# A change to a kernel

A Trainium2 kernel in raw Bass. Each change is traced through the code before it is run; then its result is given, and at the end why.

## The inputs

From the reference program:

~~~python
D_MODEL = 1024
BATCH = 1
SEQ = 256
DEPTH = 2
N_MIXERS = 2
N_HEADS = 16
HEAD_DIM = D_MODEL // N_HEADS
BLOCK_Q = 128
POOL_WINDOWS = (2, 4, 8, 16)
N_POOL_GROUPS = len(POOL_WINDOWS)
POOL_GROUP = D_MODEL // N_POOL_GROUPS
D_FF = 2816
PLE_DIM = 256
EPS = 1e-6
CHUNK = 64
Q_BLOCK = 128
ROPE_THETA = 10000.0
LN_EPS = 1e-5
RMS_EPS = 1e-6
DN_ALPHA = (2 * DEPTH) ** 0.25
DN_BETA = (8 * DEPTH) ** -0.25
N_MLA = (DEPTH + 1) // 2
N_DSA = DEPTH // 2
MLA_HEADS = 8
MLA_NOPE = 128
MLA_ROPE = 64
MLA_V = 128
MLA_Q_RANK = 384
MLA_KV_RANK = 256
MLA_IN = MLA_Q_RANK + MLA_KV_RANK + MLA_ROPE
DSA_HEADS = 8
DSA_HEAD_DIM = D_MODEL // DSA_HEADS
IDX_HEADS = 8
IDX_DIM = 64
DSA_TOPK_MAX = 256
DSA_HD = DSA_HEADS * DSA_HEAD_DIM
DSA_IN = 3 * DSA_HD + IDX_HEADS * IDX_DIM + IDX_DIM + IDX_HEADS
PEER_HEADS = 8
PEER_NKEYS = 128
PEER_EXPERTS = PEER_NKEYS * PEER_NKEYS
PEER_QDIM = 256
PEER_TOPK = 16
PEER_TOK_BLOCK = 128
_drawn_inputs = setup_inputs
def setup_inputs(seed=0):
    out = dict(first_inputs(seed))
    for name, value in second_inputs(seed + 1).items():
        if name != "x":
            out[name + "_2"] = value
    return out
def setup_inputs(seed=0):
    import zlib
    import numpy as np
    out = dict(_drawn_inputs(seed))
    spreads = {}
    factors = {'q_norm': 3.008,
     'k_norm': 3.19,
     'norm_ple': 3.528,
     'mla_q_norm_2': 8.0,
     'mla_kv_norm_2': 8.0}
    for name, (base, spread) in spreads.items():
        noise = np.random.default_rng([zlib.crc32(name.encode()), seed]).standard_normal(out[name].shape)
        drawn = base * np.exp(spread * noise) if base else spread * noise
        out[name] = __import__('jax').numpy.asarray(drawn.astype(out[name].dtype))
    for name, factor in factors.items():
        out[name] = (out[name] * factor).astype(out[name].dtype)
    return out
~~~

## The kernel

This version passes the check below. Parts that the changes do not touch are left out, as marked.

~~~python
import numpy as np
from contextlib import ExitStack, contextmanager
import concourse.bass as bass
from concourse import mybir
F32 = mybir.dt.float32
F32R = mybir.dt.float32r
U32 = mybir.dt.uint32
ALU = mybir.AluOpType
ACT = mybir.ActivationFunctionType
AX_X = mybir.AxisListType.X
P = 128
D = 1024
T = 256
TB = T // P
HALVES = 2
PARTS = TB * HALVES
KD = D // P
# ... lines 18 to 28 left out
NK = 128
K16 = 16
UNIT = 1024
RAW, SPLIT = 6, 4
# ... lines 33 to 39 left out
IDENT, IOTA, HALF, ONE, QG, KG, G_MLA = 0, 128, 256, 257, 258, 259, 260
G_NORM = 265
# ... lines 42 to 49 left out
A_XN, A_SQ = 28672, 30720
# ... lines 51 to 79 left out
    at = 0
    for part, count in unit_plan():
# ... lines 82 to 92 left out
    for at in FFN_AT:
# ... lines 94 to 99 left out
PER_FFN = sum(RELAY_PLAN)
# ... lines 101 to 114 left out
    at = 0
# ... lines 116 to 133 left out
class Tally:
    def __init__(self, eng, start=()):
        self.eng, self.at, self.step, self.i = eng, dict(start), {}, None
    def value(self, sem):
        v = self.at.get(sem.name, 0)
        return v if self.i is None else v + self.step.get(sem.name, 0) * self.i
    def after(self, sem, n=1):
        self.at[sem.name] = self.at.get(sem.name, 0) + n
        return self.value(sem)
    skip = after
    @contextmanager
    def loop(self, turns, steps):
        base = dict(self.at)
        self.step = {s.name: n for s, n in steps}
        with self.eng.Fori(0, turns) as i:
            self.i = i
            yield i
        for name in set(self.at) | set(self.step):
            grew = self.at.get(name, 0) - base.get(name, 0)
            assert grew == self.step.get(name, 0), (name, grew, self.step.get(name, 0))
            self.at[name] = base.get(name, 0) + grew * turns
        self.i, self.step = None, {}
def program(nc, stream, x_in_dram, consts, stickc, poolc, scalec, ropec, lnc, subkeys, out):
    with ExitStack() as ctx:
# ... lines 158 to 168 left out
        act_hi, act_lo = act_both[:, 0], act_both[:, 1]
# ... lines 170 to 175 left out
        def sem(name):
            return ctx.enter_context(nc.semaphore(name))
# ... lines 178 to 180 left out
        small = sb("small", [P, 96])
# ... lines 182 to 186 left out
        ps = ctx.enter_context(nc.psum_tensor("ps", [P, 8, 512], F32))
# ... lines 188 to 191 left out
        x_in = [sem(f"x_in{b}") for b in range(TB)]
        consts_in, stick_in, pool_in, rope_in, ln_in, subkeys_in = (
# ... lines 194 to 199 stand in the diff
        stat_ready = sem("stat_ready")
        mean_ready = sem("mean_ready")
        part_done = sem("part_done")
        var_ready = sem("var_ready")
        rstd_ready = sem("rstd_ready")
        scale_ready = sem("scale_ready")
        rows_ready = sem("rows_ready")
# ... lines 207 to 212 left out
        sum_ready = sem("sum_ready")
        silu_done = sem("silu_done")
        h_ready = sem("h_ready")
# ... lines 216 to 265 left out
        ident = cst[:, IDENT:IDENT + P]
        iota = cst[:, IOTA:IOTA + P]
        def area(at, n):
            return arena[:, at:at + n]
        def tok(at, n):
            return area(at, TB * n).rearrange("p (b n) -> p b n", b=TB)
        def blk(at, n, w=T):
            return area(at, n * w).rearrange("p (k t) -> p k t", k=n)
        def acc(s, n=D):
            return ps[:, 4 * s:4 * s + 4, :].rearrange("p (b h) c -> p b (h c)", b=TB)[:, :, 0:n]
        sq = tok(A_SQ, D)
        xT = blk(A_XN, KD)
# ... lines 278 to 283 stand in the diff
        keep = arena[:, :].rearrange("p (c t) -> p c t", t=T)
        stay, logw = blk(A_STAY, HEADS, PAIR), blk(A_LOGW, HEADS, PAIR)
# ... lines 286 to 289 left out
        neg_tri, neg_ones = area(A_TERMS, P), area(A_TERMS + P, P)
        neg_mask = area(A_TERMS + 2 * P, P)
# ... lines 292 to 311 left out
        gate_cells = nc.dram_tensor("gate_cells", [NK * NK * T, 1], F32)
        token = sb("token", [P, TB])
        cell, experts = hot[:, 0, :].bitcast(U32), hot[:, 1, :]
        both_rows = nc.dram_tensor("both_rows", [NK * NK, 2 * D], F32)
# ... lines 316 to 318 left out
        def half(h):
            return slice(D // HALVES * h, D // HALVES * h + D // HALVES)
# ... lines 321 to 327 left out
        def _(sp):
            for b in range(TB):
                sp.dma_start(x[:, b, :], x_in_dram[P * b:P * b + P, :]).then_inc(x_in[b], 16)
# ... lines 331 to 359 left out
            sp.wait_ge(x_ready, PARTS * 4 * DEPTH + TB * 2 * DEPTH)
# ... lines 361 to 363 left out
        def _(pool):
            t = Tally(pool)
            pool.wait_ge(consts_in, 16)
            def power(src, dst, n, ready=rstd_ready):
                pool.wait_ge(var_ready, t.after(var_ready))
                pool.tensor_tensor(small[:, dst:dst + n], small[:, src:src + n],
                                   cst[:, HALF:HALF + 1].broadcast_to([P, n]), ALU.pow).then_inc(ready, 1)
            def norm(ready=rstd_ready):
                for b in range(TB):
                    power(b, 16 + b, 1, ready)
            def x_changed(n=PARTS):
                pool.wait_ge(x_ready, t.after(x_ready, n))
            def relay(f):
                first = f * PER_FFN
                def load(n):
                    s = (first + n) % RELAY_IN
                    if n >= RELAY_IN:
                        pool.wait_ge(relay_turned, first + n - RELAY_IN + 1)
# ... lines 382 to 385 left out
                for n in range(PER_FFN):
                    s = (first + n) % RELAY_OUT
                    pool.wait_ge(relay_turned, first + n + 1)
                    for a in range(4):
                        rows = both_rows[P * (first + n):P * (first + n) + P, T * a:T * a + T]
# ... lines 391 to 413 left out
            def load_gates(copies):
                rows = gate_cells.rearrange("(c i t) o -> c i (t o)", c=NK, i=NK)
                for b in range(TB):
                    pool.wait_ge(scattered[b], 16 * PICKS // TB)
                for c in range(NK):
                    if c >= GATE_RING:
                        pool.wait_ge(weighted, c - GATE_RING + 1)
                    pool.dma_start(hot[:, c % GATE_RING, :], rows[c]).then_inc(gates_in[c % GATE_RING], 16)
# ... lines 422 to 442 left out
            for i in range(DEPTH):
# ... lines 444 to 448 left out
                if i == 0:
                    pool.dma_start(area(A_STICKC, STICK_COLS), stickc).then_inc(stick_in, 16)
                else:
                    pool.dma_start(area(A_POOLC, 2048), poolc).then_inc(pool_in, 16)
                    pool.dma_start(area(A_SCALE, D), scalec).then_inc(pool_in, 16)
# ... lines 454 to 464 left out
            for i in range(DEPTH):
                at = M_ROPE if i == 0 else S_ROPE
                pool.dma_start(area(at, ROPE_COLS), ropec).then_inc(rope_in, 16)
# ... lines 468 to 475 left out
                pool.dma_start(area(E_SK, 2048), subkeys[i]).then_inc(subkeys_in, 16)
# ... lines 477 to 489 left out
        def _(act):
# ... lines 491 to 495 left out
            def split(n=1):
                for _ in range(n):
                    u = units[0]
                    units[0] += 1
                    act.wait_ge(landed[u % RAW], t.after(landed[u % RAW], 16))
                    free = t.after(unit_used)
                    if u >= SPLIT:
                        act.wait_ge(unit_used, free)
# ... lines 504 to 527 stand in the diff
                for b in range(4):
                    act.wait_ge(turned, t.after(turned))
                    for k in (2 * b, 2 * b + 1):
# ... lines 531 to 534 left out
                    act.activation(act_hi[:, 2 * b:2 * b + 2, :], xT[:, 2 * b:2 * b + 2, :],
                                   ACT.Copy).then_inc(turned_hi, 1)
# ... lines 537 to 544 left out
            def keep_turned(dst, banks, gain=1.0):
                for n, b in enumerate(banks):
                    act.wait_ge(turned, t.after(turned))
                    act.activation(dst[:, 512 * n:512 * n + 512], ps[:, b, :], ACT.Copy,
                                   scale=gain).then_inc(turned_kept, 1)
            def product_done():
                act.wait_ge(unit_used, t.value(unit_used))
            def keep_acc(dst, s, n=D, func=ACT.Copy, roots=0):
# ... lines 553 to 555 left out
                for b in range(TB):
                    scale = small[:, 16 + b:17 + b] if roots else 1.0
                    ins = act.activation(dst[:, b, :], acc(s, n)[:, b, :], func, scale=scale)
                ins.then_inc(acc_kept, 1)
# ... lines 560 to 591 stand in the diff
                def weights_of(p):
                    act.wait_ge(c_done, p + 1)
                    act.activation(logw[:, 2 * p:2 * p + 2, :], logit(p), ACT.Exp).then_inc(w_exp, 1)
                def output_high(p):
                    act.wait_ge(o_done, t.after(o_done))
                    act.activation(act_hi[:, p, :].rearrange("p (b q) -> p b q", b=TB), mixed(p),
                                   ACT.Copy).then_inc(o_hi, 1)
# ... lines 599 to 615 left out
            def heads_high(k, bank):
                act.wait_ge(o_done, t.after(o_done))
                act.activation(act_hi[:, k, :], ps[:, bank, 0:T], ACT.Copy).then_inc(o_hi, 1)
            def attention(sm_at, pt_at):
                sm, pT = blk(sm_at, H2, PAIR), blk(pt_at, H2, PAIR)
                for n in range(H2 + 2):
                    if n < H2:
                        act.wait_ge(max_ready, t.after(max_ready))
                        for b, (lo, hi) in enumerate(((0, P), (P, PAIR))):
                            ins = act.activation(sm[:, n, lo:hi], sm[:, n, lo:hi], ACT.Exp,
                                                 bias=stats[:, 2 * n + b:2 * n + b + 1],
                                                 accum_out=stats[:, 16 + 2 * n + b:17 + 2 * n + b])
                        ins.then_inc(e_done, 1)
                    if 1 <= n <= H2:
                        act.wait_ge(p_turned, t.after(p_turned))
                        act.activation(pT[:, n - 1, :], ps[:, 4 + (n - 1) % 2, 0:PAIR], ACT.Copy).then_inc(p_kept, 1)
                    if n >= 2:
                        heads_high(n - 2, 6 + n % 2)
            def layer_norm():
                for b in range(TB):
                    act.wait_ge(mean_ready, t.after(mean_ready))
                    act.activation(sq[:, b, :], x[:, b, :], ACT.Square,
                                   bias=small[:, 12 + b:13 + b],
                                   accum_out=small[:, 4 + b:5 + b]).then_inc(stat_ready, 1)
            def exp_gates(n, at):
                act.wait_ge(best_ready, t.after(best_ready))
                e = gates[:, at:at + K16]
                act.activation(e, e, ACT.Exp, bias=stats[:, n:n + 1],
                               accum_out=stats[:, 16 + n:17 + n]).then_inc(gates_exp, 1)
            def keep_query(u, used):
                act.wait_ge(unit_used, used + u + 1)
                act.activation(area(E_Q + T * u, T), ps[:, 4 + u % 2, 0:T], ACT.Copy).then_inc(query_kept, 1)
            def keep_scores(h):
                act.wait_ge(scores_done, t.after(scores_done))
                act.activation(area(E_S + 512 * h, 512), ps[:, 6 + h % 2, :], ACT.Copy).then_inc(score_kept, 1)
            def gathered():
# ... lines 652 to 684 left out
                for g in range(PAIRED_GROUPS, len(GROUPS)):
                    gelu(g)
                    if g == PAIRED_GROUPS:
# ... lines 688 to 694 stand in the diff
                    split(KD)
                    relayed(2 * i)
# ... lines 697 to 699 left out
                    keep_turned(area(A_QT, 2048), range(4), cst[:, QG:QG + 1])
                    split(KEY_TURN + 1)
                    keep_turned(area(A_KT, 2048), range(4), cst[:, KG:KG + 1])
# ... lines 703 to 707 left out
                else:
                    split(KD)
# ... lines 710 to 716 stand in the diff
                split(KD)
                relayed(2 * i + 1)
                product_done()
                act.wait_ge(scale_ready, TB * (2 * i + 2))
                for b in range(TB):
                    act.activation(sigma[:, b, :], acc(0)[:, b, :], ACT.Sigmoid,
                                   scale=small[:, 16 + b:17 + b]).then_inc(sigma_ready, 1)
            t.skip(x_ready, PARTS)
            for i in range(DEPTH):
                if i == 0:
                    turned_high()
# ... lines 728 to 730 left out
                if i == 0:
# ... lines 732 to 738 left out
                    for c, (lo, hi) in enumerate(((0, Q_RANK), (Q_RANK, Q_RANK + KV_RANK))):
                        for b in range(TB):
                            ins = act.activation(sq[:, b, lo:hi], c_tok[:, b, lo:hi], ACT.Square,
                                                 accum_out=small[:, 8 + 2 * c + b:9 + 2 * c + b])
                    ins.then_inc(stat_ready, 1)
# ... lines 744 to 770 left out
                else:
# ... lines 772 to 784 left out
                    act.activation(area(S_KIT, T), ps[:, 2, 0:T], ACT.Copy).then_inc(turned_kept, 1)
# ... lines 786 to 833 left out
                def chunk_high(c):
                    act.wait_ge(weighted, c + 1)
                    act.activation(act_hi[:, c % RING, :], keep[:, c, :], ACT.Copy).then_inc(eh_hi, 1)
# ... lines 837 to 845 left out
        def _(dve):
# ... lines 847 to 852 left out
            def split(n=1):
                for _ in range(n):
                    u = units[0]
                    units[0] += 1
                    dve.wait_ge(hi_done, t.after(hi_done))
                    dve.tensor_tensor(w_lo[:, u % RAW, :], raw[:, u % RAW, :],
                                      w_hi[:, u % SPLIT, :].bitcast(F32), ALU.subtract).then_inc(lo_done, 1)
            def product_done(pending=0):
                dve.wait_ge(unit_used, t.at[hi_done.name] + pending - SPLIT)
            def inverse_root(b, squares, eps):
# ... lines 863 to 879 stand in the diff
                                                act_hi[:, k, :].bitcast(F32), ALU.mult, ALU.subtract)
            def turned_ln():
                for b in range(4):
                    dve.wait_ge(turned_hi, t.after(turned_hi))
                    dve.tensor_tensor(act_lo[:, 2 * b:2 * b + 2, :], xT[:, 2 * b:2 * b + 2, :],
                                      act_hi[:, 2 * b:2 * b + 2, :].bitcast(F32), ALU.subtract).then_inc(act_ready, 1)
            def variance(b):
                dve.wait_ge(stat_ready, t.after(stat_ready, HALVES))
                at = 8 + HALVES * b
# ... lines 889 to 918 stand in the diff
                def relay(n):
                    dve.wait_ge(relay_in[n % RELAY_IN], 16 * (n // RELAY_IN + 1))
                    if n >= RELAY_OUT:
                        dve.wait_ge(relay_out[n % RELAY_OUT], 64 * (n // RELAY_OUT))
                    dve.transpose(area(A_RELAY_OUT + UNIT * (n % RELAY_OUT), UNIT)
                                  .rearrange("p (c k s) -> p c k s", c=4, k=KD),
                                  area(A_RELAY_IN + UNIT * (n % RELAY_IN), UNIT)
                                  .rearrange("p (k c r) -> p c k r", k=KD, c=4)).then_inc(relay_turned, 1)
                def relays(c):
# ... lines 928 to 938 stand in the diff
                    dve.tensor_tensor(prod[:, s, :], silu[:, s, :], gate_up_sum[:, s, T:2 * T],
                                      ALU.mult).then_inc(h_ready, 1)
                    if not last:
                        split()
                    dve.wait_ge(h_hi_ready, t.after(h_hi_ready))
# ... lines 944 to 958 stand in the diff
                flat = rows.rearrange("p b n -> p (b n)")
                sqf = sq.rearrange("p b n -> p (b n)")
                step(dve.tensor_tensor(sqf, flat, flat, ALU.mult))
                split()
                step(dve.tensor_reduce(small[:, 32:64], sqf.rearrange("p (h d) -> p h d", d=HD), AX_X, ALU.add))
                dve.tensor_scalar(small[:, 32:64], small[:, 32:64], scale, eps, ALU.mult,
                                  ALU.add).then_inc(var_ready, 1)
                split(4)
                dve.wait_ge(rstd_ready, t.after(rstd_ready))
                heads = flat.rearrange("p (h d) -> p h d", d=HD)
                dve.tensor_tensor(heads, heads, small[:, 64:96].unsqueeze(2).broadcast_to([P, 32, HD]),
                                  ALU.mult).then_inc(rows_ready, 1)
# ... lines 971 to 975 left out
            def stick_terms():
# ... lines 977 to 980 left out
                dve.tensor_scalar(neg_ones, area(A_STICKC + PAIR + P, P), -1.0, None, ALU.mult).then_inc(terms_ready, 1)
# ... lines 982 to 1055 left out
            def residual(b, h, c):
                step(dve.scalar_tensor_tensor(x[:, b, c], x[:, b, c], ALPHA, acc(0)[:, b, c], ALU.mult, ALU.add,
                                              accum_out=small[:, 8 + HALVES * b + h:9 + HALVES * b + h]))
            def mean(b):
                at = 8 + HALVES * b
                step(dve.tensor_tensor(small[:, at:at + 1], small[:, at:at + 1], small[:, at + 1:at + 2], ALU.add))
                dve.tensor_scalar(small[:, 12 + b:13 + b], small[:, at:at + 1], -1.0 / D, None,
                                  ALU.mult).then_inc(mean_ready, 1)
            def layer_norm(rows=False, pending=1):
# ... lines 1065 to 1071 stand in the diff
                dve.wait_ge(mean_ready, t.after(mean_ready, TB))
                for b in range(TB):
                    dve.wait_ge(stat_ready, t.after(stat_ready))
                    inverse_root(b, small[:, 4 + b:5 + b], LN_EPS)
                    for h in range(HALVES):
                        dve.tensor_scalar(x[:, b, half(h)], x[:, b, half(h)], small[:, 12 + b:13 + b],
                                          small[:, 16 + b:17 + b], ALU.add, ALU.mult).then_inc(rows_ready, 1)
            def finish_block(b, loaded, value):
                dve.wait_ge(loaded, value)
                xb = x[:, b, :]
                step(dve.tensor_tensor(xb, xb, ln_g, ALU.mult))
                dve.tensor_tensor(xb, xb, ln_b, ALU.add).then_inc(x_ready, 1)
            def finish_x():
                t.after(ln_in, 16)
                for b in range(TB):
                    finish_block(b, ln_in, t.value(ln_in))
# ... lines 1088 to 1094 stand in the diff
                    split(KD)
                    stick_terms()
                    head_norm(q_tok, 1.0, HD * EPS)
                    head_norm(k_tok, 1.0 / HD, EPS)
                    t.skip(acc_kept)
                    stick_breaking()
                    split(KD - 1)
                    for n in range(PARTS):
                        b, c = part(n, 1)
                        dve.tensor_tensor(x[:, b, c], acc(0)[:, b, c], x[:, b, c], ALU.add).then_inc(x_ready, 1)
                else:
                    split(KD)
                    t.skip(acc_kept)
                    turned_low()
                    dve.wait_ge(pool_in, t.after(pool_in, 32))
                    for n in range(PARTS):
# ... lines 1111 to 1122 stand in the diff
                    dve.tensor_tensor(x[:, b, c], sq[:, b, c], x[:, b, c], ALU.add).then_inc(x_ready, 1)
            for i in range(DEPTH):
                if i == 0:
                    turned_low()
# ... lines 1127 to 1131 left out
                if i == 0:
# ... lines 1133 to 1142 left out
                    dve.wait_ge(stat_ready, t.after(stat_ready))
# ... lines 1144 to 1146 left out
                    dve.wait_ge(rstd_ready, t.after(rstd_ready))
# ... lines 1148 to 1151 left out
                    ins.then_inc(rows_ready, 1)
# ... lines 1153 to 1159 left out
                    rope(heads_of(M_ROT, H2, ROPE), heads_of(M_QR, H2, ROPE), heads_of(M_RA, H2, ROPE),
                         heads_of(M_RB, H2, ROPE), tables, 32).then_inc(rows_ready, 1)
# ... lines 1162 to 1166 left out
                else:
# ... lines 1168 to 1179 left out
                    dve.tensor_copy(kid[:, :, IDX:P], kid[:, :, 0:IDX]).then_inc(rows_ready, 1)
                    split(KD)
                    dve.wait_ge(acc_kept, t.after(acc_kept))
                    rope(heads_of(S_QROT, H2, P), heads_of(A_Q, H2, P), heads_of(S_RA, H2, P),
                         heads_of(S_RB, H2, P), wide, 64).then_inc(rows_ready, 1)
# ... lines 1185 to 1206 left out
                    rope(heads_of(S_KROT, H2, P), heads_of(A_K, H2, P), heads_of(S_RA, H2, P),
                         heads_of(S_RB, H2, P), wide, 64).then_inc(rows_ready, 1)
# ... lines 1209 to 1287 left out
                def decode(n):
# ... lines 1289 to 1291 left out
                    for f in range(2):
                        half = eq[:, K16 * f:K16 * f + K16, :]
# ... lines 1294 to 1310 left out
                def merge(n, half):
                    mine, h, b = picks_of(n), n // TB, n % TB
                    first = slice(column(b), column(b) + K16 * h)
# ... lines 1314 to 1340 left out
                def rows_gathered():
# ... lines 1342 to 1346 left out
                    def dot(p, b):
                        dve.wait_ge(row_in[p % ROW_RING], 16 * (p // ROW_RING + 1))
                        dve.scalar_tensor_tensor(
                            row[:, p % ROW_RING, 0:D], row[:, p % ROW_RING, 0:D], 1.0, x_rows[:, b, :], ALU.mult, ALU.mult,
                            accum_out=dots[:, p:p + 1]).then_inc(dot_done, 1)
# ... lines 1352 to 1384 left out
                step(dve.scalar_tensor_tensor(pad[:, X_P1:X_P1 + P], ident, 1.0, iota, ALU.mult, ALU.mult,
                                              accum_out=token[:, 0:1]))
# ... lines 1387 to 1416 left out
        def _(pe):
# ... lines 1418 to 1431 left out
            def rows(set_, n_units, n=D, fresh=True, at=0, then={}, by_part=False, late=()):
# ... lines 1433 to 1447 left out
            def turn(blocks, bank):
                for n, src in enumerate(blocks):
                    for b in range(TB):
                        ins = pe.transpose(ps[:, bank, T * n + P * b:T * n + P * b + P], src[:, b, :], ident)
                ins.then_inc(turned, 1)
# ... lines 1453 to 1472 stand in the diff
                              start=True, stop=False, skip_group_check=True)
            def ffn():
                def features(bank, fresh=False):
                    s = unit()
                    for k in range(KD):
# ... lines 1478 to 1482 left out
                        ins = pe.matmul(ps[:, bank, T:2 * T], low, act_hi[:, k, :], start=False, stop=k == KD - 1,
                                        skip_group_check=True)
                    return ins
                def gate_up(s, fresh=False):
                    features(4 + 2 * s, fresh).then_inc(unit_used, 1)
                    features(5 + 2 * s).then_inc(unit_used, 1)
                def down(s, last=False):
                    pe.wait_ge(h_lo_ready, t.after(h_lo_ready))
                    slot = unit()
                    for b in range(TB):
                        lhs = h_hi[:, s, P * b:P * b + P], h_lo[:, s, P * b:P * b + P]
                        for h in range(HALVES):
                            ins = mm3(ps[:, 2 * b + h, :], lhs, w(slot, 512 * h, 512), False, last,
                                      skip_group_check=True)
                            if last and (b, h) != (TB - 1, HALVES - 1):
# ... lines 1498 to 1505 stand in the diff
                        gate_up(j % 2)
                        down(j % 2)
                t.skip(sum_ready, 2)
# ... lines 1509 to 1554 left out
            def attention(sm_at, pt_at, terms):
# ... lines 1556 to 1588 left out
                        scores(n + 3)
                t.skip(s_used, 4)
# ... lines 1591 to 1597 stand in the diff
                    def turn_keys():
                        pe.wait_ge(rows_ready, t.after(rows_ready))
                        pe.wait_ge(turned_kept, t.after(turned_kept, 4))
                        turn_rows(k_tok, range(4))
                    rows(0, KD)
                    rows(1, KD, fresh=False)
                    pe.wait_ge(acc_kept, t.after(acc_kept))
                    pe.wait_ge(rows_ready, t.after(rows_ready))
                    turn_rows(q_tok, range(4))
                    pe.wait_ge(acc_kept, t.after(acc_kept))
                    rows(1, KD, fresh=False, then={KEY_TURN: turn_keys})
                    stick_breaking()
                    rows(0, KD, fresh=False, by_part=True, late=(KD - 2, KD - 1))
                else:
# ... lines 1612 to 1625 left out
                    for b in range(TB):
                        for g in range(4):
                            dst = ps[:, 2 * b + g // 2, T * (g % 2):T * (g % 2) + T]
                            mm3(dst, a(2 * g, P * b, P), w(s0, T * g, T), True, False)
                            ins = mm3(dst, a(2 * g + 1, P * b, P), w(s1, T * g, T), False, True)
# ... lines 1631 to 1637 stand in the diff
                sp_, s0, s1 = unit(), unit(), unit()
                for b in range(TB):
                    for h in range(HALVES):
                        for n, s in enumerate((s0, s1)):
                            ins = mm3(ps[:, 4 + 2 * b + h, :], w(sp_, T * n + P * b, P), w(s, 512 * h, 512),
                                      n == 0, n == 1)
# ... lines 1644 to 1649 stand in the diff
                    pe.wait_ge(x_ready, t.after(x_ready, PARTS))
                    turn_by_halves(x)
                else:
                    norm(x)
                if i == 0:
                    c_tok, krd = tok(M_C, 704), tok(M_KRD, P)
                    rows(0, KD, 704)
                    pe.wait_ge(rows_ready, t.after(rows_ready))
# ... lines 1658 to 1686 left out
                    pe.wait_ge(rows_ready, t.after(rows_ready))
# ... lines 1688 to 1695 left out
                else:
                    qiT, kiT = blk(S_IT, 4), area(S_KIT, T)
                    def turn_indexer():
                        pe.wait_ge(acc_kept, t.after(acc_kept))
                        pe.wait_ge(rows_ready, t.after(rows_ready))
# ... lines 1701 to 1721 left out
                    pe.wait_ge(rows_ready, t.after(rows_ready))
                    turn_rows(tok(S_QROT, D), range(4))
                    pe.wait_ge(acc_kept, t.after(acc_kept))
                    pe.wait_ge(rows_ready, t.after(rows_ready))
# ... lines 1726 to 1832 left out
def _columns(w, chunk=P):
# ... lines 1834 to 1911 left out
def _shape_tables():
# ... lines 1913 to 1926 left out
    for at, dim in ((0, ROPE), (512, P)):
        inv = np.float32(10000.0) ** (-np.arange(0, dim, 2, dtype=np.float32) / np.float32(dim))
        ang = np.arange(T, dtype=np.float32)[:, None] * inv[None, :].astype(np.float32)
        half = dim // 2
# ... lines 1931 to 1933 left out
    chunk = np.arange(T) // 64
# ... lines 1935 to 1963 left out
~~~

## The check

Each version is built for the chip and then run in the instruction-level simulator with its race detector on. The run must end, and the outputs must be finite and agree with the reference within bounds. A version can fail by a data race, a semaphore race, a deadlock, NaN or inf, wrong values, a read of memory that it has not written, or a refusal by the build. The simulator fills memory that was never written with NaN and refuses most reads of bytes that still belong to an earlier tile.

## Change 1, to the kernel above

~~~diff
--- before.py
+++ after.py
@@ -194,6 +194,10 @@
             sem(n) for n in ("consts_in", "stick_in", "pool_in", "rope_in", "ln_in", "subkeys_in"))
         first_ln_in = sem("first_ln_in")
         act_step = sem("act_step")
+        gate_ready = sem("gate_ready")
+        roots_spread = sem("roots_spread")
+        roots_kept = sem("roots_kept")
+        half_roots = sem("half_roots")
         sigma_ready = sem("sigma_ready")
         dve_step = sem("dve_step")
         x_ready = sem("x_ready")
@@ -278,6 +282,7 @@
         q_tok, k_tok, v_tok = tok(A_Q, D), tok(A_K, D), tok(A_V, D)
         qT, kT = blk(A_QT, KD), blk(A_KT, KD)
         silu, prod = blk(A_FFN, 2), blk(A_FFN + 2 * T, 2)
+        spread = area(A_XN, T)
         gate_up_sum, gate_up_low = blk(A_FFN + 8 * T, 2, 2 * T), blk(A_FFN + 12 * T, 2, 2 * T)
         def two(a):
             return a.rearrange("p (n t) -> p n t", n=2)
@@ -504,24 +509,26 @@
                     act.activation(w_hi[:, u % SPLIT, :], raw[:, u % RAW, :], ACT.Copy).then_inc(hi_done, 1)
             def unit_steps(n):
                 return [(landed[s], 16 * n // RAW) for s in range(RAW)] + [(unit_used, n)]
-            def squares(first=False):
+            def square(b, h, first=False):
+                if first:
+                    act.wait_ge(x_in[b], 16)
+                else:
+                    act.wait_ge(x_ready, t.after(x_ready))
+                n = 8 + HALVES * b + h
+                act.activation(sq[:, b, half(h)], x[:, b, half(h)], ACT.Square,
+                               accum_out=small[:, n:n + 1]).then_inc(stat_ready, 1)
+            def squares():
                 for b in range(TB):
                     for h in range(HALVES):
-                        if first:
-                            act.wait_ge(x_in[b], 16)
-                        else:
-                            act.wait_ge(x_ready, t.after(x_ready))
-                        n = 8 + HALVES * b + h
-                        act.activation(sq[:, b, half(h)], x[:, b, half(h)], ACT.Square,
-                                       accum_out=small[:, n:n + 1]).then_inc(stat_ready, 1)
-            def turned_high(gain=None, banks=4):
-                for b in range(banks):
+                        square(b, h)
+            def turned_high(gain=None, banks=range(4), at=4):
+                for b in banks:
                     act.wait_ge(turned, t.after(turned))
                     if gain is None:
-                        ins = act.activation(act_hi[:, 2 * b:2 * b + 2, :], ps[:, 4 + b, :], ACT.Copy)
+                        ins = act.activation(act_hi[:, 2 * b:2 * b + 2, :], ps[:, at + b, :], ACT.Copy)
                     else:
                         for k in (2 * b, 2 * b + 1):
-                            ins = act.activation(act_hi[:, k, :], ps[:, 4 + b, (k % 2) * T:(k % 2) * T + T],
+                            ins = act.activation(act_hi[:, k, :], ps[:, at + b, (k % 2) * T:(k % 2) * T + T],
                                                  ACT.Copy, scale=cst[:, gain + k:gain + k + 1])
                     ins.then_inc(turned_hi, 1)
             def turned_ln(n):
@@ -560,32 +567,40 @@
             def relayed(f):
                 for s in range(RELAY_OUT):
                     act.wait_ge(relay_out[s], 64 * len(range(s, (f + 1) * PER_FFN, RELAY_OUT)))
-            def norm(g, pending, first=False):
-                squares(first)
-                split()
+            def early_norm(g, pending, first=False, at=4):
+                gain = G_NORM + KD * g
+                square(0, 0, first)
+                square(0, 1, first)
                 if first:
+                    split()
                     act.wait_ge(consts_in, 16)
-                turned_high(G_NORM + KD * g)
-                split(pending - 1)
+                turned_high(gain, range(2), at)
+                square(1, 0, first)
+                turned_high(gain, range(2, 4), at)
+                square(1, 1, first)
+                split(pending - first)
             def late_norm(g):
                 turned_high(G_NORM + KD * g)
                 split()
                 squares()
             def ffn():
-                def chunk(s, units_after=1, splits=3):
+                def chunk(s, units_after=1, splits=3, spread_roots=False):
                     act.wait_ge(unit_used, t.value(unit_used) + units_after)
                     act.activation(two(gate_up_low[:, s, :]), ps[:, 4 + 2 * s:6 + 2 * s, T:2 * T],
                                    ACT.Copy).then_inc(low_kept, 1)
                     split()
-                    act.wait_ge(sum_ready, t.after(sum_ready))
+                    if spread_roots:
+                        act.wait_ge(roots_spread, t.after(roots_spread))
+                        act.activation(spread, ps[:, 0, 0:T], ACT.Copy).then_inc(roots_kept, 1)
+                    act.wait_ge(gate_ready, t.after(gate_ready))
                     act.activation(silu[:, s, :], gate_up_sum[:, s, 0:T], ACT.Silu).then_inc(silu_done, 1)
                     split()
                     act.wait_ge(h_ready, t.after(h_ready))
                     act.activation(h_hi[:, s, :], prod[:, s, :], ACT.Copy).then_inc(h_hi_ready, 1)
                     split(splits - 2)
-                chunk(0, 2, 2)
+                chunk(0, 2, 2, True)
                 chunk(1, 2)
-                with t.loop(5, [(h_ready, 4), (sum_ready, 4)] + unit_steps(12)):
+                with t.loop(5, [(h_ready, 4), (gate_ready, 4)] + unit_steps(12)):
                     for j in range(4):
                         chunk(j % 2)
             def stick_breaking():
@@ -688,7 +703,7 @@
                         diagonals(g - 1)
                     diagonals(g)
             for i in range(DEPTH):
-                norm(4 * i, SPLIT if i == 0 else 3, i == 0)
+                early_norm(4 * i, SPLIT if i == 0 else 3, i == 0, 0 if i else 4)
                 ffn()
                 late_norm(4 * i + 1)
                 if i == 0:
@@ -710,7 +725,7 @@
                     relayed(2 * i)
                     keep_acc(q_tok, 0, roots=3)
                     turned_high()
-                norm(4 * i + 2, 1 + i)
+                early_norm(4 * i + 2, 1 + i)
                 ffn()
                 late_norm(4 * i + 3)
                 act.preload_act_table_set("sigmoid_and_others")
@@ -863,17 +878,17 @@
                 dve.tensor_scalar(small[:, b:b + 1], squares, 1.0 / D, eps, ALU.mult,
                                   ALU.add).then_inc(var_ready, 1)
                 dve.wait_ge(rstd_ready, t.after(rstd_ready))
-            def turned_low(gain=None):
+            def turned_low(gain=None, at=4):
                 for b in range(4):
                     dve.wait_ge(turned_hi, t.after(turned_hi))
                     if gain is None:
                         ins = dve.tensor_tensor(act_lo[:, 2 * b:2 * b + 2, :].rearrange("p k t -> p (k t)"),
-                                                ps[:, 4 + b, :],
+                                                ps[:, at + b, :],
                                                 act_hi[:, 2 * b:2 * b + 2, :].rearrange("p k t -> p (k t)").bitcast(F32),
                                                 ALU.subtract)
                     else:
                         for k in (2 * b, 2 * b + 1):
-                            ins = low_with_gain(k, ps[:, 4 + b, (k % 2) * T:(k % 2) * T + T], gain)
+                            ins = low_with_gain(k, ps[:, at + b, (k % 2) * T:(k % 2) * T + T], gain)
                     ins.then_inc(act_ready, 1)
             def low_with_gain(k, src, gain):
                 return dve.scalar_tensor_tensor(act_lo[:, k, :], src, cst[:, gain + k:gain + k + 1],
@@ -889,30 +904,24 @@
                 step(dve.tensor_tensor(small[:, at:at + 1], small[:, at:at + 1], small[:, at + 1:at + 2], ALU.add))
                 dve.tensor_scalar(small[:, b:b + 1], small[:, at:at + 1], 1.0 / D, EPS, ALU.mult,
                                   ALU.add).then_inc(var_ready, 1)
-            def norm(g, pending, first=False):
-                for b in range(TB):
-                    if b or first:
-                        variance(b)
-                    dve.wait_ge(rstd_ready, t.after(rstd_ready))
-                    for h in range(HALVES):
-                        dve.tensor_scalar(sq[:, b, half(h)], x[:, b, half(h)], small[:, 16 + b:17 + b], None,
-                                          ALU.mult).then_inc(rows_ready, 1)
+            def early_norm(g, pending, first=False, at=4):
                 if first:
                     dve.wait_ge(consts_in, 16)
                     split()
-                turned_low(G_NORM + KD * g)
-                split(pending - first)
+                turned_low(G_NORM + KD * g, at)
+                split()
+                for b in range(TB):
+                    variance(b)
+                split(pending - first - 1)
             def late_norm(g, pending):
                 turned_low(G_NORM + KD * g)
                 split(pending)
                 for b in range(TB):
                     variance(b)
-            def part(n, pending, root=True):
+            def part(n, pending):
                 if n < PARTS - 1:
                     dve.wait_ge(part_done, t.after(part_done))
                 else:
-                    if root:
-                        variance(0)
                     product_done(pending)
                 return n // HALVES, half(n % HALVES)
             def ffn():
@@ -928,11 +937,15 @@
                     for _ in range(RELAY_PLAN[c]):
                         relay(relayed[0])
                         relayed[0] += 1
-                def chunk(s, splits=3, last=False):
+                def chunk(s, splits=3, last=False, spread_roots=False):
                     dve.wait_ge(low_kept, t.after(low_kept))
                     dve.tensor_tensor(two(gate_up_sum[:, s, :]), ps[:, 4 + 2 * s:6 + 2 * s, 0:T],
                                       two(gate_up_low[:, s, :]), ALU.add).then_inc(sum_ready, 1)
                     dve.wait_ge(sum_ready, t.after(sum_ready))
+                    if spread_roots:
+                        dve.wait_ge(roots_kept, t.after(roots_kept))
+                    dve.tensor_tensor(gate_up_sum[:, s, 0:T], gate_up_sum[:, s, 0:T], spread,
+                                      ALU.mult).then_inc(gate_ready, 1)
                     if not last:
                         split()
                     dve.wait_ge(silu_done, t.after(silu_done))
@@ -944,15 +957,18 @@
                     dve.tensor_tensor(h_lo[:, s, :], prod[:, s, :], h_hi[:, s, :].bitcast(F32),
                                       ALU.subtract).then_inc(h_lo_ready, 1)
                     split(splits if last else splits - 2)
-                chunk(0, 2)
+                chunk(0, 2, spread_roots=True)
+                dve.wait_ge(rstd_ready, t.after(rstd_ready, TB))
+                dve.tensor_scalar(small[:, 20:22], small[:, 16:18], 0.5, None, ALU.mult).then_inc(half_roots, 1)
+                dve.wait_ge(half_roots, t.after(half_roots))
                 relays(0)
                 for c in range(1, FC - 1):
                     chunk(c % 2)
                     relays(c)
                 chunk(1, 2, True)
                 for n in range(PARTS):
-                    b, c = part(n, 2, False)
-                    dve.scalar_tensor_tensor(x[:, b, c], acc(0)[:, b, c], 0.5, x[:, b, c], ALU.mult,
+                    b, c = part(n, 2)
+                    dve.scalar_tensor_tensor(x[:, b, c], acc(0)[:, b, c], small[:, 20 + b:21 + b], x[:, b, c], ALU.mult,
                                              ALU.add).then_inc(x_ready, 1)
             def head_norm(rows, scale, eps):
                 dve.wait_ge(acc_kept, t.after(acc_kept))
@@ -1065,7 +1081,7 @@
                 if rows:
                     dve.wait_ge(up_used, PICKS)
                 for n in range(PARTS):
-                    b, c = (n // HALVES, half(n % HALVES)) if rows else part(n, pending, False)
+                    b, c = (n // HALVES, half(n % HALVES)) if rows else part(n, pending)
                     residual(b, n % HALVES, c)
                     if n % HALVES == HALVES - 1:
                         mean(b)
@@ -1088,7 +1104,7 @@
             step(dve.memset(zero[:, :].bitcast(F32), 0.0))
             dve.memset(hot[:, :, :], 0.0).then_inc(blank_ready, 1)
             for i in range(DEPTH):
-                norm(4 * i, SPLIT if i == 0 else 3, i == 0)
+                early_norm(4 * i, SPLIT if i == 0 else 3, i == 0, 0 if i else 4)
                 ffn()
                 late_norm(4 * i + 1, 2)
                 if i == 0:
@@ -1111,12 +1127,12 @@
                         b, c = part(n, 2)
                         step(dve.tensor_tensor(sq[:, b, c], acc(0)[:, b, c], area(A_SCALE, D)[:, c], ALU.mult))
                         dve.tensor_tensor(x[:, b, c], sq[:, b, c], x[:, b, c], ALU.add).then_inc(x_ready, 1)
-                norm(4 * i + 2, 1 + i)
+                early_norm(4 * i + 2, 1 + i)
                 ffn()
                 late_norm(4 * i + 3, 2)
                 split(KD)
                 for n in range(PARTS):
-                    b, c = part(n, 3, i == 0)
+                    b, c = part(n, 3)
                     if n % HALVES == 0:
                         dve.wait_ge(sigma_ready, t.after(sigma_ready))
                     step(dve.tensor_tensor(sq[:, b, c], acc(1)[:, b, c], sigma[:, b, c], ALU.mult))
@@ -1453,20 +1469,22 @@
             def turn_rows(src, banks):
                 for n, bank in enumerate(banks):
                     turn([src[:, :, P * k:P * k + P] for k in (2 * n, 2 * n + 1)], bank)
-            def turn_by_halves(src, ready=None, before=0):
+            def turn_by_halves(src, ready=None, before=0, loaded=None, at=4):
                 for b in range(TB):
+                    if loaded is not None:
+                        pe.wait_ge(loaded[b], 16)
                     for k in range(KD):
                         if ready is not None and k % (KD // HALVES) == 0:
                             pe.wait_ge(ready, before + HALVES * b + k // (KD // HALVES) + 1)
-                        ins = pe.transpose(ps[:, 4 + k // 2, T * (k % 2) + P * b:T * (k % 2) + P * b + P],
+                        ins = pe.transpose(ps[:, at + k // 2, T * (k % 2) + P * b:T * (k % 2) + P * b + P],
                                            src[:, b, P * k:P * k + P], ident)
                         if b == TB - 1 and k % 2:
                             ins.then_inc(turned, 1)
             def norm(src=sq):
                 turn_by_halves(src, rows_ready, t.value(rows_ready))
                 t.skip(rows_ready, PARTS)
-            def late_norm(changes):
-                turn_by_halves(x, x_ready, PARTS * (changes - 1))
+            def late_norm(changes, at=4):
+                turn_by_halves(x, x_ready, PARTS * (changes - 1), at=at)
             def open_acc():
                 for b in range(4):
                     pe.matmul(ps[:, b, :], zero[0:1, :], zero[0:1, :].unsqueeze(1).broadcast_to([1, 4, P]),
@@ -1498,8 +1516,14 @@
                                 ins.then_inc(part_done, 1)
                     ins.then_inc(unit_used, 1)
                 gate_up(0, True)
+                pe.wait_ge(rstd_ready, t.after(rstd_ready, TB))
+                for b in range(TB):
+                    root = small[:, 16 + b:17 + b].broadcast_to([P, P])
+                    ins = pe.matmul(ps[:, 0, P * b:P * b + P], root, ident, start=True, stop=True)
+                ins.then_inc(roots_spread, 1)
+                gate_up(1)
+                pe.wait_ge(roots_kept, t.after(roots_kept))
                 open_acc()
-                gate_up(1)
                 with t.loop(5, [(lo_done, 12), (h_lo_ready, 4), (sum_ready, 4)]):
                     for j in range(4):
                         pe.wait_ge(sum_ready, t.after(sum_ready))
@@ -1591,7 +1615,10 @@
                 pe.wait_ge(act_ready, t.after(act_ready, 2))
             pe.wait_ge(consts_in, 16)
             for i in range(DEPTH):
-                norm()
+                if i == 0:
+                    turn_by_halves(x, loaded=x_in)
+                else:
+                    late_norm(4 * i, 0)
                 ffn()
                 late_norm(4 * i + 1)
                 if i == 0:
@@ -1631,7 +1658,9 @@
                             if g % 2 and (b, g) != (TB - 1, 3):
                                 ins.then_inc(part_done, 1)
                     ins.then_inc(unit_used, 2)
-                norm()
+                late_norm(4 * i + 2)
+                if i == 0:
+                    t.skip(rstd_ready, 2)
                 ffn()
                 late_norm(4 * i + 3)
                 rows(0, KD)
@@ -1644,6 +1673,7 @@
                         if (b, h) != (TB - 1, HALVES - 1):
                             ins.then_inc(part_done, 1)
                 ins.then_inc(unit_used, 3)
+                pe.wait_ge(sigma_ready, t.after(sigma_ready, TB))
             t.skip(x_ready, PARTS * (4 * DEPTH - 1))
             for i in range(DEPTH):
                 if i == 0:
~~~

### Trace

1. The hunks in order.
- Semaphores `gate_ready`, `roots_spread`, `roots_kept`, `half_roots` are added.
- `spread = area(A_XN, T)` is arena columns 28672 to 28928.
- ACT: `squares` is split into `square`. `turned_high` takes an iterable `banks` and a base `at`. `norm` becomes `early_norm`. The ffn chunk gains the spread copy and waits on `gate_ready`.
- ACT calls: `at` is 0 for norm 4 and 4 elsewhere.
- DVE: `turned_low` takes `at`. `early_norm` computes both variances and no longer scales x. `part` loses `root`. Each chunk multiplies the gate by `spread`. `small[:, 20:22]` holds the half roots, and the last ffn update scales by them.
- PE: `turn_by_halves` takes `loaded` and `at`. `ffn` makes two root matmuls in bank 0 and opens the accumulator later. The calls change, with one `t.skip(rstd_ready, 2)` and one wait on `sigma_ready`.

2. Arithmetic. The transposed rows are now gain·x without the root r. The gate becomes r·g through `spread`, the up half stays without r, and the output factor is 0.5·r per token. So silu(rg)·u·W·0.5r equals the old 0.5·silu(rg)·(ru)·W. The hi/lo split is relative to the value, so the missing root costs no precision.

3. Does `spread` hold r along the free dimension? `root` is `small[:, 16 + b:17 + b].broadcast_to([P, P])` as the stationary operand and `ident` the moving one. Output [m, n] = Σp r[p]·ident[p, n] = r[n], on every partition. Block b lands in columns 128b to 128b+127, which is the token order used by `turn_by_halves`. Both operands are fp32 in SBUF and the output is 128 fp32 columns of one bank. The second `start=True` clears bits of bank 0, but the Trainium skill's PSUM page says data stays, so block 0 survives for ACT's read.

4. Bank 0 around those matmuls. In ffn 1 nothing used it earlier. In ffns 2 and 4 DVE read acc(0) for the x updates; PE waits for all four `x_ready` counts in `late_norm`. In ffn 3 it held transposes; PE waits `rstd_ready`, which follows `variance`, which follows all of DVE's `turned_low`. After them, `pe.wait_ge(roots_kept, ...)` precedes `open_acc()`, so the copy `ps[:, 0, 0:T]` is over before the bank is zeroed.

5. `rstd_ready` counts. Pool raises two per early norm and one per `head_norm`, two of those in i = 0. PE waits for 2, then skips 2 and waits for 6, then 8 and 10. DVE: 2, head norms 3 and 4, then 6, 8, 10. They agree. Pool's calls of `norm` are left out; the old DVE waits needed the same two per early norm.

6. `rows_ready`: DVE drops four increments per early norm and PE drops the matching `t.skip(rows_ready, PARTS)`. Later PE waits start from the head-norm count of 2 on both sides. No other engine's printed line waits on it.

7. `x_ready` on PE. `late_norm(4 * i, 0)` with i = 1 waits 13 to 16, the parts of the fourth change (ffn, mixer, ffn, gated update). `late_norm(4 * i + 2)` waits 5 to 8 for i = 0 and 21 to 24 for i = 1. Both match. For i = 0 the first turn waits `x_in[b]` at 16, raised by the loads of exactly x[:, b, :].

8. Could the transposes of norm 4 start over live PSUM? They begin when part (0, 0) is done, while DVE still reads acc(1) in banks 5 to 7. They go to banks 0 to 3. acc(0) was read there by the two Sigmoids, and `pe.wait_ge(sigma_ready, t.after(sigma_ready, TB))` closes that. `gate_up(0)` into banks 4 and 5 needs act_hi and act_lo; the wait stands in lines left out, while `act_ready` itself follows DVE's reads of acc(1). For norms 2 and 6 the target is banks 4 to 7, and DVE's remaining reads are in banks 0 to 3; the earlier contents were consumed to form the operands of PE's preceding product.

9. Order on ACT in `early_norm`: square(0,0), square(0,1), two banks, square(1,0), two banks, square(1,1). The first `turned` rises at b = 1, k = 1, after x_ready part 3, and the third after part 4. Neither depends on a later square, so no cycle. Bank reads follow `turned`, while PE is writing another bank.

10. `sq` is overwritten by `square(b, h)` while DVE may use it in the gated update. DVE's read `sq[:, b, c]` for the same part raises the `x_ready` waited for, and the other parts are disjoint.

11. Split totals. First norm: ACT 1 + 3 = 4, DVE 1 + 1 + 2 = 4. pending 1: ACT 1, DVE 1 + 0. pending 2: 2 and 2. pending 3: 3 and 3. So `product_done` gets the same counts as before. `variance` sits after one split, whose ACT partner follows square(1,1) only; nothing waits back on DVE's variance there.

12. Chunk 0 as a cycle test. PE: gate_up(0), `rstd_ready`, `roots_spread`, gate_up(1) with units 2 and 3 already split, then `roots_kept`. ACT: low copy, split, `roots_spread`, copy, `roots_kept`, `gate_ready`. DVE: sum, `roots_kept`, multiply, `gate_ready`, split, `silu_done`. Each wait has an earlier producer. DVE's own `rstd_ready` wait comes before `relays(0)`, and Pool's powers need only `var_ready`, already raised. Where Pool's relay calls stand is left out.

13. Loop counts. `gate_ready`: ACT 1 + 1 + 5·4 = 22; DVE one per chunk for FC chunks. A middle trip: PE overwrites bank 4 or 6 after `sum_ready`, whose DVE add already waited for ACT's `low_kept`. DVE's in-place gate write follows its own `sum_ready` wait, and the next sum in slot s follows `silu_done`.

14. `small[:, 16:18]` is next written by Pool after the late variance, which follows the ffn's `x_ready`; PE and DVE have read it by then. `small[:, 20:22]` is written before use, with a self wait on `half_roots`. Printed lines use no such columns otherwise.

15. Does anything else live in `spread`'s bytes during an ffn? `xT` shares them, but its printed uses are in `turned_ln`, called in the later stage. The relay, FFN and constant offsets are left out, so an overlap cannot be shown.

16. Signatures. Every printed `part` call has two arguments and every printed `turned_high` call leaves `banks` alone or passes a range. An integer `banks` in a left-out ACT line would stop the build; none is printed.

17. Weighing: no printed line fails. The riskiest new access is PE's transposing into banks 0 to 3 for norm 4, closed by the `sigma_ready` wait; the next is bank 0's reuse, closed by `roots_kept`. The remaining doubt is in unseen offsets and callers. The forecast is that the version passes.

Verdict before the run: it passes the check (chance of passing: 77 in 100).

### Result

The version passed the check. It also gave the right result on a Trainium2 chip.

## Why change 1 passed

A near version failed with a data race:

~~~text
PsumBankConflict: PSUM bank conflict (core 0): PE WRITE(ps) and the earlier DVE READ(ps) both use PSUM bank 5, partitions 0-31, and nothing orders them: the earlier instruction is DVE instruction #526 and engine PE is only synchronized with DVE instructions through #525.
Prior Instruction I-9055 : DVE TensorTensor wait:S[part_done]>=11 out=[dt.float32@arena_set+31232:[[32768, 128], [1, 512]]] in=[dt.float32@ps_set+2560:[[4096, 128], [1, 512]], dt.float32@arena_set+512:[[32768, 128], [1, 512]]] op=AluOpType.mult  update:S[dve_step]++1
[cut]
~~~

From that version to this one (the hunks that bear on the fault; 4 others are left out):

~~~diff
--- before.py
+++ after.py
@@ -522,12 +522,12 @@
                     for h in range(HALVES):
                         square(b, h)
-            def turned_high(gain=None, banks=range(4)):
+            def turned_high(gain=None, banks=range(4), at=4):
                 for b in banks:
                     act.wait_ge(turned, t.after(turned))
                     if gain is None:
-                        ins = act.activation(act_hi[:, 2 * b:2 * b + 2, :], ps[:, 4 + b, :], ACT.Copy)
+                        ins = act.activation(act_hi[:, 2 * b:2 * b + 2, :], ps[:, at + b, :], ACT.Copy)
                     else:
                         for k in (2 * b, 2 * b + 1):
-                            ins = act.activation(act_hi[:, k, :], ps[:, 4 + b, (k % 2) * T:(k % 2) * T + T],
+                            ins = act.activation(act_hi[:, k, :], ps[:, at + b, (k % 2) * T:(k % 2) * T + T],
                                                  ACT.Copy, scale=cst[:, gain + k:gain + k + 1])
                     ins.then_inc(turned_hi, 1)
@@ -704,5 +704,5 @@
                     diagonals(g)
             for i in range(DEPTH):
-                early_norm(4 * i, SPLIT if i == 0 else 3, i == 0)
+                early_norm(4 * i, SPLIT if i == 0 else 3, i == 0, 0 if i else 4)
                 ffn()
                 late_norm(4 * i + 1)
@@ -879,15 +879,15 @@
                                   ALU.add).then_inc(var_ready, 1)
                 dve.wait_ge(rstd_ready, t.after(rstd_ready))
-            def turned_low(gain=None):
+            def turned_low(gain=None, at=4):
                 for b in range(4):
                     dve.wait_ge(turned_hi, t.after(turned_hi))
                     if gain is None:
                         ins = dve.tensor_tensor(act_lo[:, 2 * b:2 * b + 2, :].rearrange("p k t -> p (k t)"),
-                                                ps[:, 4 + b, :],
+                                                ps[:, at + b, :],
                                                 act_hi[:, 2 * b:2 * b + 2, :].rearrange("p k t -> p (k t)").bitcast(F32),
                                                 ALU.subtract)
                     else:
                         for k in (2 * b, 2 * b + 1):
-                            ins = low_with_gain(k, ps[:, 4 + b, (k % 2) * T:(k % 2) * T + T], gain)
+                            ins = low_with_gain(k, ps[:, at + b, (k % 2) * T:(k % 2) * T + T], gain)
                     ins.then_inc(act_ready, 1)
             def low_with_gain(k, src, gain):
@@ -1105,5 +1105,5 @@
             dve.memset(hot[:, :, :], 0.0).then_inc(blank_ready, 1)
             for i in range(DEPTH):
-                early_norm(4 * i, SPLIT if i == 0 else 3, i == 0)
+                early_norm(4 * i, SPLIT if i == 0 else 3, i == 0, 0 if i else 4)
                 ffn()
                 late_norm(4 * i + 1, 2)
@@ -1477,5 +1477,5 @@
                         if ready is not None and k % (KD // HALVES) == 0:
                             pe.wait_ge(ready, before + HALVES * b + k // (KD // HALVES) + 1)
-                        ins = pe.transpose(ps[:, 4 + k // 2, T * (k % 2) + P * b:T * (k % 2) + P * b + P],
+                        ins = pe.transpose(ps[:, at + k // 2, T * (k % 2) + P * b:T * (k % 2) + P * b + P],
                                            src[:, b, P * k:P * k + P], ident)
                         if b == TB - 1 and k % 2:
@@ -1484,6 +1484,6 @@
                 turn_by_halves(src, rows_ready, t.value(rows_ready))
                 t.skip(rows_ready, PARTS)
-            def late_norm(changes):
-                turn_by_halves(x, x_ready, PARTS * (changes - 1))
+            def late_norm(changes, at=4):
+                turn_by_halves(x, x_ready, PARTS * (changes - 1), at=at)
             def open_acc():
                 for b in range(4):
@@ -1619,5 +1619,5 @@
                     turn_by_halves(x, loaded=x_in)
                 else:
-                    late_norm(4 * i)
+                    late_norm(4 * i, 0)
                 ffn()
                 late_norm(4 * i + 1)
@@ -1674,4 +1674,5 @@
                             ins.then_inc(part_done, 1)
                 ins.then_inc(unit_used, 3)
+                pe.wait_ge(sigma_ready, t.after(sigma_ready, TB))
             t.skip(x_ready, PARTS * (4 * DEPTH - 1))
             for i in range(DEPTH):
~~~

The weak point is the norm that opens the second trip. `late_norm(4 * i, 0)` with i = 1 lets PE transpose columns k = 0 to 3 of block 0 once `x_ready` reaches 13, when DVE has finished only part 0 of the gated update. DVE still has parts 1 to 3 of `acc(1)` to read, in banks 5 to 7.

The near version transposed into `4 + k // 2`. Its k = 2 and 3 go to bank 5 under the part 0 wait. The message shows DVE #526 reading `ps_set+2560`, which is bank 5 (2560 / 512), with `part_done` at 11: nine from two ffns and the mixer, then the gate's second part. That is the multiply of part 1; #525 is likely part 0's add into x.

Here `at + k // 2` with `at` = 0 sends the transposes to banks 0 to 3, and ACT's `turned_high` and DVE's `turned_low` follow through `0 if i else 4`. Those banks held `acc(0)`, which the two Sigmoids read, so `pe.wait_ge(sigma_ready, t.after(sigma_ready, TB))` is needed as well; no run shown moves the transposes to banks 0 to 3 without that wait.

The rule is in the PSUM page and the message: two engines on one bank and quadrant must be ordered, by bank rather than by address.

The trace in hindsight. Step 8 decided it: it saw DVE still reading banks 5 to 7 when the transposes begin, the move to banks 0 to 3, and the `sigma_ready` wait. Step 7's counts (13 to 16, 5 to 8, 21 to 24) recompute, as do step 5's 2, 6, 8, 10 and step 13's 22.



Step 15 left the bytes of `spread` open, and steps 5, 12 and 16 rested on Pool calls or ACT lines left out. The simulator pass settles those for the simulated run: no race, hang or build refusal. The chip result is its own evidence that the outputs are right there.

To carry over. When a norm starts on partial `x_ready` counts, list which PSUM banks the other engine still reads for the later parts. If the transposes move to other banks, find the wait that covers those banks' last reader.
